# A change to a kernel

A Trainium2 kernel in Tile. Each change is traced through the code before it is run; then its result is given, and at the end why.

## The inputs

From the reference program:

~~~python
D_MODEL = 1024
BATCH = 1
SEQ = 512
DEPTH = 2
HEAD_DIM = 64
A_HEADS = 4
B_HEADS = 6
C_Q_HEADS = 6
C_KV_HEADS = 2
C_GROUP = C_Q_HEADS // C_KV_HEADS
A_W = A_HEADS * HEAD_DIM
B_W = B_HEADS * HEAD_DIM
C_W = C_Q_HEADS * HEAD_DIM
C_KV_W = C_KV_HEADS * HEAD_DIM
Q_BLOCK = 128
BAND_BLOCK = 128
SWA_WINDOW = 128
DILATED_PATTERNS = ((128, 1), (512, 4), (2048, 16))
ROPE_THETA = 10000.0
RMS_EPS = 1e-6
SPLIT_SIZES = (A_W, A_W, A_W, A_HEADS, A_W,
               B_W, B_W, B_W, B_W,
               C_W, C_KV_W, C_KV_W, C_W,
               D_MODEL, D_MODEL, D_MODEL)
IN_COLS = sum(SPLIT_SIZES)
kernel_name = "hybrid_fox_dilated_swa_gated_block"
_drawn_inputs = setup_inputs
def setup_inputs(seed: int = 0) -> dict:
    key = jax.random.key(seed)
    ks = jax.random.split(key, 10)
    f32 = jnp.float32
    x = jax.random.normal(ks[0], (BATCH, SEQ, D_MODEL), f32)
    norm_g = 1.0 + 0.05 * jax.random.normal(ks[1], (DEPTH, D_MODEL), f32)
    w_in = jax.random.normal(ks[2], (DEPTH, D_MODEL, IN_COLS), f32) * D_MODEL ** -0.5
    b_forget = 2.5 + 0.5 * jax.random.normal(ks[3], (DEPTH, A_HEADS), f32)
    sinks = 0.5 * jax.random.normal(ks[4], (DEPTH, C_Q_HEADS), f32)
    w_br_a = jax.random.normal(ks[5], (DEPTH, A_W, D_MODEL), f32) * A_W ** -0.5
    w_br_b = jax.random.normal(ks[6], (DEPTH, B_W, D_MODEL), f32) * B_W ** -0.5
    w_br_c = jax.random.normal(ks[7], (DEPTH, C_W, D_MODEL), f32) * C_W ** -0.5
    w_out = jax.random.normal(ks[8], (DEPTH, D_MODEL, D_MODEL), f32) * D_MODEL ** -0.5
    final_norm_g = 1.0 + 0.05 * jax.random.normal(ks[9], (D_MODEL,), f32)
    return {"x": x, "norm_g": norm_g, "w_in": w_in, "b_forget": b_forget, "sinks": sinks,
            "w_br_a": w_br_a, "w_br_b": w_br_b, "w_br_c": w_br_c, "w_out": w_out,
            "final_norm_g": final_norm_g}
def setup_inputs(seed=0):
    import zlib
    import numpy as np
    out = dict(_drawn_inputs(seed))
    spreads = {}
    factors = {'norm_g': 2.834, 'sinks': 8.0}
    for name, (base, spread) in spreads.items():
        noise = np.random.default_rng([zlib.crc32(name.encode()), seed]).standard_normal(out[name].shape)
        drawn = base * np.exp(spread * noise) if base else spread * noise
        out[name] = __import__('jax').numpy.asarray(drawn.astype(out[name].dtype))
    for name, factor in factors.items():
        out[name] = (out[name] * factor).astype(out[name].dtype)
    return out
~~~

## The kernel

This version passes the check below.

~~~python
from contextlib import ExitStack
import concourse.bass as bass
import concourse.tile as tile
from concourse import mybir
from concourse._compat import with_exitstack
F32 = mybir.dt.float32
F32R = mybir.dt.float32r
AF = mybir.ActivationFunctionType
ALU = mybir.AluOpType
P = 128
S = 512
D = 1024
L = 2
KT = 8
HD = 64
EPS = 1e-6
BIG = 1e30
COL = dict(qa=0, ka=256, va=512, fa=768, za=772, qb=1028, kb=1412, vb=1796, zb=2180,
           qc=2564, kc=2948, vc=3076, zc=3204, ga=3588, gb=4612, gc=5636)
NBR = (2, 3, 3)
CH = 520
RING = 6
def _chunks():
    out = []
    for l in range(L):
        for k in range(KT):
            out.append((("v", l, k), 512))
        for j in range(4):
            out.append((("f", l, j), 520))
        cols = []
        for n, w in (("qa", 2), ("ka", 2), ("za", 2), ("qb", 3), ("kb", 3), ("zb", 3),
                     ("qc", 3), ("kc", 1), ("zc", 3), ("ga", 8), ("gb", 8), ("gc", 8)):
            cols += [COL[n] + P * i for i in range(w)]
        for c in cols:
            for h in range(2):
                out.append((("u", l, c, h), 512))
        for br in range(3):
            for i in range(8):
                out.append((("p", l, br, i), P * NBR[br]))
        for e in range(8):
            for h in range(2):
                out.append((("o", l, e, h), 512))
    return out
def _offsets():
    off, at = {}, 0
    for key, n in _chunks():
        off[key] = (at, n)
        at += P * n
    return off, at
@with_exitstack
def tile_trunk(ctx: ExitStack, tc: tile.TileContext, xT, wpk, gT, gfT, bfg, snk,
               mask_a, mask_b, mask_c, ident_d, upper_d, cos_d, sin_d, out):
    nc = tc.nc
    off, _ = _offsets()
    sb = ctx.enter_context(tc.tile_pool(name="sb", bufs=1))
    pp = ctx.enter_context(tc.tile_pool(name="pp", bufs=1, space=bass.MemoryType.PSUM))
    ctx.enter_context(tc.manual_schedule())
    uid = [0]
    def T(shape, dt, tag, bufs=1):
        uid[0] += 1
        return sb.tile(shape, dt, tag=tag, name=f"{tag}_{uid[0]}", bufs=bufs)
    def PS(tag, bufs):
        uid[0] += 1
        return pp.tile([P, S], F32, tag=tag, name=f"{tag}_{uid[0]}", bufs=bufs)
    def mm_bank():
        return PS("mm", 3)
    def att_bank():
        return PS("att", 4)
    def pv_bank():
        return PS("pv", 1)
    def tmp():
        return T([P, S], F32, "tmp", 5)
    def rd(ap):
        return ap.bitcast(F32)
    def const(src, shape, tag):
        t = T(shape, F32, tag)
        nc.gpsimd.dma_start(t, src)
        return t
    g_sb = T([P, L, KT], F32, "g")
    nc.scalar.dma_start(g_sb, gT)
    x1d = tc.dram_tile([P, KT, S], F32, name="x1d")
    ones = T([P, 1], F32, "ones")
    nc.vector.memset(ones, 1.0)
    items = []
    deferred = []
    def add(pe, post=None, chunks=()):
        items.append((list(chunks), pe, post))
    def defer(fn):
        deferred.append(fn)
    def mm3(ps, wh, wl, xh, xl, first, last):
        nc.tensor.matmul(ps, wh, xh, start=first, stop=False)
        nc.tensor.matmul(ps, wh, xl, start=False, stop=False)
        nc.tensor.matmul(ps, wl, xh, start=False, stop=last)
    def unit(l, col):
        return [("u", l, col, h) for h in range(2)]
    def run_unit(HL, xh, xl):
        ps = mm_bank()
        for k in range(KT):
            wh, wl = HL[k // 4]
            c = (k % 4) * P
            mm3(ps, wh[:, c:c + P], wl[:, c:c + P], xh[k], xl[k], k == 0, k == KT - 1)
        return ps
    XH, XL = [None] * KT, [None] * KT
    st = {}
    def split_x(x, l, k):
        XH[k] = T([P, S], F32R, f"xh{k}")
        XL[k] = T([P, S], F32R, f"xl{k}")
        g = g_sb[:, l, k:k + 1]
        nc.scalar.activation(XH[k], x, AF.Copy, scale=g)
        nc.vector.scalar_tensor_tensor(XL[k], x, g, rd(XH[k]), op0=ALU.mult, op1=ALU.subtract)
    def square_sum(x, k):
        if k == 0:
            st["acc"] = T([P, S], F32, "acc")
            nc.scalar.activation(st["acc"], x, AF.Square)
        else:
            sq = tmp()
            nc.scalar.activation(sq, x, AF.Square)
            nc.gpsimd.tensor_tensor(st["acc"], st["acc"], sq, op=ALU.add)
    def rms_pe(_):
        ps = st["ss"] = pv_bank()
        for tb in range(4):
            nc.tensor.matmul(ps[:, tb:tb + 1], st["acc"][:, tb * P:(tb + 1) * P], ones,
                             start=True, stop=True)
    def rms_post():
        v = T([P, 4], F32, "rv")
        r0 = T([P, 4], F32, "r0")
        t = T([P, 4], F32, "rt")
        r = st["r"] = T([P, 4], F32, "r")
        nc.vector.tensor_scalar(v, st["ss"][:, 0:4], 1.0 / D, EPS, op0=ALU.mult, op1=ALU.add)
        nc.scalar.activation(t, v, AF.Ln)
        nc.scalar.activation(r0, t, AF.Exp, scale=-0.5)
        nc.vector.tensor_tensor(t, v, r0, op=ALU.mult)
        nc.vector.tensor_tensor(t, t, r0, op=ALU.mult)
        nc.vector.tensor_scalar(t, t, -0.5, 1.5, op0=ALU.mult, op1=ALU.add)
        nc.vector.tensor_tensor(r, r0, t, op=ALU.mult)
    def rbc_pe(_):
        ps = st["rb"] = pv_bank()
        for tb in range(4):
            nc.tensor.transpose(ps[:, tb * P:(tb + 1) * P],
                                st["r"][:, tb:tb + 1].to_broadcast([P, P]), st["ident"])
    def rbc_post():
        rbc = st["rbc"] = T([P, S], F32, "rbc")
        nc.scalar.copy(rbc, st["rb"])
        cosr = st["cosr"] = T([P, S], F32, "cosr")
        sinr = st["sinr"] = T([P, S], F32, "sinr")
        nc.vector.tensor_tensor(cosr, st["cos"], rbc, op=ALU.mult)
        nc.gpsimd.tensor_tensor(sinr, st["sin"], rbc, op=ALU.mult)
    def v_item(l, k):
        def pe(HL):
            if k == 0:
                st["vb"] = [att_bank() for _ in range(4)]
            wh, wl = HL[0]
            for tb in range(4):
                xh, xl = XH[k][:, tb * P:(tb + 1) * P], XL[k][:, tb * P:(tb + 1) * P]
                ps = st["vb"][tb]
                nc.tensor.matmul(ps, xh, wh[:, :S], start=k == 0, stop=False)
                nc.tensor.matmul(ps, xh, wl[:, :S], start=False, stop=False)
                nc.tensor.matmul(ps, xl, wh[:, :S], start=False, stop=k == KT - 1)
        add(pe, None, [("v", l, k)])
    def vbc_evac():
        st["VB"] = []
        for tb in range(4):
            t = T([P, 8, P], F32R, f"vb{tb}")
            ps = st["vb"][tb].rearrange("p (h d) -> p h d", h=8)
            r = st["r"][:, tb:tb + 1]
            nc.scalar.activation(t[:, :, :HD], ps, AF.Copy, scale=r)
            nc.vector.scalar_tensor_tensor(t[:, :, HD:], ps, r, rd(t[:, :, :HD]),
                                           op0=ALU.mult, op1=ALU.subtract)
            st["VB"].append(t)
    def va_item(l):
        W = 260
        def one(HL, tb, ps):
            n = 0
            for j in range(4):
                wh, wl = HL[j]
                for kk in range(2):
                    k = 2 * j + kk
                    xh, xl = XH[k][:, tb * P:(tb + 1) * P], XL[k][:, tb * P:(tb + 1) * P]
                    w = slice(kk * W, (kk + 1) * W)
                    nc.tensor.matmul(ps[:, :W], xh, wh[:, w], start=k == 0, stop=False)
                    nc.tensor.matmul(ps[:, :W], xh, wl[:, w], start=False, stop=False)
                    nc.tensor.matmul(ps[:, :W], xl, wh[:, w], start=False, stop=k == KT - 1)
        def pe(HL):
            st["va"] = []
            for tb in range(4):
                ps = att_bank() if tb == 3 else mm_bank()
                one(HL, tb, ps)
                st["va"].append(ps)
        def post():
            st["VA"] = []
            f = st["f"] = T([P, 4, 4], F32, "f")
            for tb in range(4):
                t = T([P, 4, P], F32R, f"va{tb}")
                ps = st["va"][tb]
                p3 = ps[:, :256].rearrange("p (h d) -> p h d", h=4)
                r = st["r"][:, tb:tb + 1]
                nc.vector.scalar_tensor_tensor(f[:, tb, :], ps[:, 256:260], r,
                                               st["bf"][:, 4 * l:4 * l + 4],
                                               op0=ALU.mult, op1=ALU.add)
                nc.scalar.activation(t[:, :, :HD], p3, AF.Copy, scale=r)
                nc.vector.scalar_tensor_tensor(t[:, :, HD:], p3, r, rd(t[:, :, :HD]),
                                               op0=ALU.mult, op1=ALU.subtract)
                st["VA"].append(t)
            e = T([P, 4, 4], F32, "fe")
            nc.scalar.activation(e, f, AF.Abs)
            nc.scalar.activation(e, e, AF.Exp, scale=-1.0)
            nc.scalar.activation(e, e, AF.Ln, bias=1.0)
            lf = st["lf"] = T([P, 4, 4], F32, "lf")
            nc.vector.scalar_tensor_tensor(lf, f, 0.0, e, op0=ALU.min, op1=ALU.subtract)
        return pe, post, [("f", l, j) for j in range(4)]
    def cum_pe(_):
        ps = st["cu"] = pv_bank()
        lf = st["lf"]
        o3 = ps[:, 0:16].rearrange("p (b h) -> p b h", b=4)
        nc.tensor.matmul(ps[:, 0:16], st["upper"], lf.rearrange("p b h -> p (b h)"),
                         start=True, stop=False)
        ob = ones.to_broadcast([P, P])
        for b in range(3):
            n = 3 - b
            nc.tensor.matmul(o3[:, b + 1:4, :], ob, lf[:, b:b + 1, :].to_broadcast([P, n, 4]),
                             start=False, stop=b == 2)
    def cum_post():
        c8 = T([P, 16], F32, "c8")
        ch = T([P, 16], F32R, "ch")
        cc = st["cc"] = T([P, 16, 2], F32, "cc")
        nc.vector.tensor_scalar(c8, st["cu"][:, 0:16], -8.0, None, op0=ALU.mult)
        nc.vector.tensor_copy(ch, c8)
        nc.vector.tensor_copy(cc[:, :, 0], rd(ch))
        nc.vector.tensor_tensor(cc[:, :, 1], c8, rd(ch), op=ALU.subtract)
    def crow_prep(p):
        cb = st["cb"] = T([P, 4, P], F32, "tmp", 5)
        cc = st["cc"].rearrange("p (b h) t -> p b h t", b=4)
        c4 = cb.rearrange("p b (w r) -> p b w r", w=4)
        for n, h in ((0, 2 * p + 1), (2, 2 * p)):
            nc.gpsimd.tensor_copy(c4[:, :, n:n + 2, :],
                                  cc[:, :, h, :].unsqueeze(3).to_broadcast([P, 4, 2, 32]))
    def crow_item(p):
        def pe(_):
            ps = st["cr"] = pv_bank()
            for tb in range(4):
                nc.tensor.transpose(ps[:, tb * P:(tb + 1) * P], st["cb"][:, tb, :], st["ident"])
        def post():
            ps = st["cr"]
            nc.scalar.copy(st["K2", 2 * p][HD:, :], ps[HD:, :])
            nc.scalar.copy(st["K2", 2 * p + 1][:HD, :], ps[:HD, :])
        add(pe, post)
    def qk_tile():
        return T([P, S], F32R, "qk", 12)
    def roped(ps, dst):
        t = tmp()
        nc.vector.tensor_tensor(t, ps, st["cosr"], op=ALU.mult)
        sw = tmp()
        for a, b in ((0, 32), (32, 0), (64, 96), (96, 64)):
            nc.scalar.copy(sw[a:a + 32, :], ps[b:b + 32, :])
        nc.gpsimd.tensor_tensor(sw, sw, st["sinr"], op=ALU.mult)
        nc.gpsimd.tensor_tensor(t, t, sw, op=ALU.add)
        return t
    def plain(ps):
        t = tmp()
        nc.vector.tensor_tensor(t, ps, st["rbc"], op=ALU.mult)
        return t
    def q_fill(t, h, aug):
        for o in range(2):
            a, b = slice(HD * o, HD * o + HD), slice(HD - HD * o, 2 * HD - HD * o)
            q = st["QS", h + o] = qk_tile()
            if aug:
                q2 = st["Q2", h + o] = qk_tile()
                nc.gpsimd.memset(rd(q2[b, :]), 1.0 / 32)
            nc.scalar.copy(q[a, :], t[a, :])
            nc.vector.tensor_tensor(q[b, :], t[a, :], rd(q[a, :]), op=ALU.subtract)
            if aug:
                nc.scalar.copy(q2[a, :], t[a, :])
    def k_fill(t, h, aug):
        for o in range(2):
            a, b = slice(HD * o, HD * o + HD), slice(HD - HD * o, 2 * HD - HD * o)
            kh = st["KH", h + o] = qk_tile()
            k2 = st["K2", h + o] = qk_tile()
            nc.scalar.copy(kh[a, :], t[a, :])
            nc.vector.tensor_tensor(k2[a, :], t[a, :], rd(kh[a, :]), op=ALU.subtract)
            nc.scalar.copy(kh[b, :], t[a, :])
            if not aug:
                nc.gpsimd.tensor_tensor(k2[b, :], t[a, :], rd(kh[a, :]), op=ALU.subtract)
    def qk_item(l, kind, n, h):
        rope = kind[1] != "a"
        d = {}
        def pe(HL):
            d["ps"] = run_unit(HL, XH, XL)
        def post():
            t = roped(d["ps"], None) if rope else plain(d["ps"])
            fill = q_fill if kind[0] == "q" else k_fill
            if rope:
                defer(lambda: fill(t, h, False))
            else:
                fill(t, h, True)
        add(pe, post, unit(l, COL[kind] + P * n))
    def z_item(l, kind, n, pair):
        d = {}
        def pe(HL):
            d["ps"] = run_unit(HL, XH, XL)
        def post():
            zr = tmp()
            nc.vector.scalar_tensor_tensor(zr, d["ps"], 0.25, st["rbc"], op0=ALU.mult, op1=ALU.mult)
            sz = st["sz", pair] = T([P, S], F32, "sz", 2)
            nc.scalar.activation(sz, zr, AF.Tanh, scale=2.0)
            nc.vector.scalar_tensor_tensor(sz, sz, 1.0, zr, op0=ALU.add, op1=ALU.mult)
        add(pe, post, unit(l, COL[kind] + P * n))
    NSB = (2, 2, 3, 4)
    def s_item(l, h):
        d = {}
        band = h >= 10
        def pe(_):
            q = st["QS", h]
            q2 = st["Q2", h] if h < 4 else q
            kv = h if not band else 100 + (h - 10) // 3
            kh, k2 = st["KH", kv], st["K2", kv]
            d["ps"] = []
            def blk(ps, i, a, n):
                qs = slice(i * P, (i + 1) * P)
                nc.tensor.matmul(ps, q[:, qs], kh[:, a:a + n], start=True, stop=False)
                nc.tensor.matmul(ps, q2[:, qs], k2[:, a:a + n], start=False, stop=True)
            if band:
                for b in range(2):
                    bank = att_bank()
                    for j in range(2):
                        i = 2 * b + j
                        blk(bank[:, j * 256:(j + 1) * 256], i, max(0, i - 1) * P, 256)
                    d["ps"] += [bank[:, 0:P] if b == 0 else bank[:, 0:256], bank[:, 256:512]]
            else:
                bank = att_bank()
                blk(bank[:, 0:256], 0, 0, 256)
                blk(bank[:, 256:512], 1, 0, 256)
                d["ps"] += [bank[:, 0:P], bank[:, 256:512]]
                for i, n in ((2, 384), (3, 512)):
                    bank = att_bank()
                    blk(bank[:, :n], i, 0, n)
                    d["ps"].append(bank[:, :n])
        def post():
            pt = st["P"] = T([P, 1280], F32, "P")
            ng = T([P, 4], F32, "ng", 2)
            den = T([P, 4], F32, "den", 2)
            at = 0
            blks = []
            for i in range(4):
                n = d["ps"][i].shape[-1]
                if band:
                    m = st["mc"][:, 256 - n:256]
                    init = st["nsnk"][:, l * 6 + h - 10:l * 6 + h - 9]
                else:
                    m = st["ma" if h < 4 else "mb"][:, 384 - P * i:512]
                    init = 3.0e38
                pb = pt[:, at:at + n]
                nc.vector.tensor_tensor_reduce(pb, d["ps"][i], m, -0.125, init, ALU.add, ALU.min,
                                               accum_out=ng[:, i:i + 1])
                nc.scalar.activation(pb, pb, AF.Exp, bias=ng[:, i:i + 1], scale=-1.0,
                                     accum_out=den[:, i:i + 1])
                blks.append(pb)
                at += n
            es = None
            if band:
                es = T([P, 4], F32, "es", 2)
                nc.scalar.activation(es, ng, AF.Exp, bias=st["snk"][:, l * 6 + h - 10:l * 6 + h - 9])
            def scale():
                if band:
                    nc.vector.tensor_tensor(den, den, es, op=ALU.add)
                nc.vector.reciprocal(den, den)
                for i in range(4):
                    nc.vector.tensor_scalar(blks[i], blks[i], den[:, i:i + 1], None, op0=ALU.mult)
            defer(scale)
        add(pe, post)
    def t_item(h):
        d = {}
        band = h >= 10
        def pe(_):
            pt = st["P"]
            def tr(ps, c, src):
                nc.tensor.transpose(ps[:, c * P:(c + 1) * P], pt[:, src * P:(src + 1) * P], st["ident"])
            if band:
                b0, b1 = att_bank(), att_bank()
                diag = lambda i: 0 if i == 0 else 2 * i
                prev = lambda i: 2 * i - 1
                for c, s in enumerate((diag(3), diag(1), prev(2))):
                    tr(b0, c, s)
                for c, s in enumerate((diag(2), prev(3), diag(0), prev(1))):
                    tr(b1, c, s)
                d["bk"] = [(b0, 384, 128), (b1, 512, 512)]
            else:
                at = (0, 1, 3, 6)
                b0, b1, b2 = att_bank(), att_bank(), att_bank()
                for i in range(4):
                    tr(b0, i, at[i])
                tr(b1, 0, at[3] + 3)
                for i in range(1, 4):
                    tr(b1, i, at[i] + 1)
                for i in range(2, 4):
                    tr(b2, i - 2, at[i] + 2)
                d["bk"] = [(b0, 512, 896), (b1, 512, 128), (b2, 256, 640)]
        def post():
            for bk, n, o in d["bk"]:
                hh = st["PH"][:, o:o + n]
                nc.scalar.copy(hh, bk[:, :n])
                nc.vector.tensor_tensor(st["PL"][:, o:o + n], bk[:, :n], rd(hh), op=ALU.subtract)
        add(pe, post)
    def pv_item(l, h, pair):
        d = {}
        band = h >= 10
        def pe(_):
            ps = d["ps"] = pv_bank()
            if h < 4:
                v = [st["VA"][j][:, h, :] for j in range(4)]
            else:
                n = h - 4 if not band else 6 + (h - 10) // 3
                v = [st["VB"][j][:, n, :] for j in range(4)]
            if band:
                plan = ((0, 768, 0, 256), (2, 512, 256, 256), (1, 256, 128, 256), (3, 0, 256, 256))
            else:
                plan = ((0, 896, 0, 512), (1, 256, 128, 384), (2, 640, 256, 256), (3, 0, 256, 256))
            for w, src in enumerate((st["PH"], st["PL"])):
                for m, (j, o, q, n) in enumerate(plan):
                    nc.tensor.matmul(ps[:, q:q + n], v[j], src[:, o:o + n],
                                     start=w == 0 and m == 0, stop=w == 1 and m == 3)
        def post():
            ps = d["ps"]
            o = h % 2
            if o == 0:
                st["ys"] = T([P, S], F32, "ys", 2)
            ys = st["ys"]
            yl = tmp()
            nc.scalar.copy(yl[:HD, :], ps[HD:, :])
            nc.vector.tensor_tensor(ys[HD * o:HD * o + HD, :], ps[:HD, :], yl[:HD, :], op=ALU.add)
            if o:
                nc.vector.tensor_tensor(ys, ys, st["sz", pair], op=ALU.mult)
                yh = T([P, S], F32R, "y", 10)
                yo = T([P, S], F32R, "y", 10)
                nc.scalar.copy(yh, ys)
                nc.vector.tensor_tensor(yo, ys, rd(yh), op=ALU.subtract)
                st["Y", pair] = (yh, yo)
        add(pe, post)
    def m_item(l, br, i):
        base = (0, 2, 5)[br]
        d = {}
        def pe(HL):
            d["g"] = run_unit(HL, XH, XL)
            ps = d["p"] = mm_bank()
            wh, wl = HL[2]
            n = NBR[br]
            for kk in range(n):
                yh, yo = st["Y", base + kk]
                mm3(ps, wh[:, kk * P:(kk + 1) * P], wl[:, kk * P:(kk + 1) * P], yh, yo,
                    kk == 0, kk == n - 1)
        def post():
            gr = tmp()
            nc.vector.tensor_tensor(gr, d["g"], st["rbc"], op=ALU.mult)
            nc.scalar.activation(gr, gr, AF.Tanh, scale=0.5)
            if br == 0:
                m = st["M", i] = T([P, S], F32, "mg", 8)
                nc.vector.scalar_tensor_tensor(m, gr, 1.0, d["p"], op0=ALU.add, op1=ALU.mult)
                return
            m = st["M", i]
            nc.vector.scalar_tensor_tensor(gr, gr, 1.0, d["p"], op0=ALU.add, op1=ALU.mult)
            if br == 1:
                nc.gpsimd.tensor_tensor(m, m, gr, op=ALU.add)
                return
            nc.vector.tensor_tensor(m, m, gr, op=ALU.add)
            pair = []
            for w in range(2):
                n = 2 * i + w
                pair.append(T([P, S], F32R, "qk", 12) if n < 12 else T([P, S], F32R, "y", 10))
            nc.scalar.copy(pair[0], m)
            nc.vector.tensor_tensor(pair[1], m, rd(pair[0]), op=ALU.subtract)
            st["MH", i], st["ML", i] = pair
        add(pe, post, unit(l, COL["g" + "abc"[br]] + P * i) + [("p", l, br, i)])
    def load_res(l, e):
        t = st["xr", e] = T([P, S], F32, "sz", 2)
        nc.sync.dma_start(t, xT[:, e, :] if l == 0 else x1d[:, e, :])
    def o_item(l, e):
        d = {}
        def pe(HL):
            if e == 0:
                load_res(l, 0)
                load_res(l, 1)
            d["ps"] = run_unit(HL, [st["MH", i] for i in range(8)], [st["ML", i] for i in range(8)])
        def post():
            x1 = tmp() if l == 0 else T([P, S], F32, f"xh{e}")
            nc.vector.tensor_tensor(x1, d["ps"], st["xr", e], op=ALU.add)
            if e + 2 < 8:
                load_res(l, e + 2)
            if l == 0:
                nc.sync.dma_start(x1d[:, e, :], x1)
                split_x(x1, 1, e)
            else:
                st["X2", e] = x1
            square_sum(x1, e)
        add(pe, post, [("o", l, e, h) for h in range(2)])
    xs = [T([P, S], F32, "mg", 8) for _ in range(KT)]
    def start_x(k):
        nc.scalar.dma_start(xs[k], xT[:, k, :])
    def add_list(*its):
        for f in its:
            f()
    def layer(l):
        if l == 0:
            for k in range(KT):
                v_item(0, k)
        pe, post, ch = va_item(l)
        add(lambda _: rms_pe(_), rms_post)
        def va_pe(HL):
            vbc_evac_done = []
            pe(HL)
        add(lambda _: None, vbc_evac)
        add(va_pe, post, ch)
        add(rbc_pe, rbc_post)
        qk_item(l, "qa", 0, 0)
        add(cum_pe, lambda: (cum_post(), crow_prep(0)))
        qk_item(l, "ka", 0, 0)
        crow_item(0)
        qk_item(l, "qa", 1, 2)
        def Sx(h):
            s_item(l, h)
        def Tx(h):
            t_item(h)
        def Vx(h):
            pv_item(l, h, h // 2)
        def K(kind, n, h):
            qk_item(l, kind, n, h)
        def Z(kind, n, pair):
            z_item(l, kind, n, pair)
        def M(br, i):
            m_item(l, br, i)
        fill_b = {
            0: [lambda: Z("za", 0, 0)],
            1: [lambda: (add(lambda _: None, lambda: crow_prep(1)), K("ka", 1, 2), crow_item(1))],
            2: [lambda: K("kb", 0, 4)],
            3: [lambda: K("qb", 1, 6)],
            4: [lambda: Z("zb", 0, 2)],
            5: [lambda: K("qb", 2, 8), lambda: K("kb", 2, 8)],
            6: [lambda: M(0, 1), lambda: M(0, 2)],
            7: [lambda: K("kc", 0, 100)],
            8: [lambda: K("qc", 0, 10), lambda: M(0, 4)],
            9: [lambda: K("qc", 1, 12)],
            10: [lambda: M(0, 5)],
            11: [lambda: M(0, 6), lambda: Z("zc", 0, 5)],
            12: [lambda: M(1, 0), lambda: M(1, 1)],
            13: [lambda: M(1, 2)],
            14: [lambda: M(1, 4)],
            15: [lambda: M(1, 6)],
        }
        fill_a = {
            1: [lambda: K("qb", 0, 4)],
            2: [lambda: Z("za", 1, 1)],
            3: [lambda: None],
            4: [lambda: K("kb", 1, 6)],
            5: [lambda: M(0, 0)],
            6: [lambda: None],
            7: [lambda: Z("zb", 1, 3)],
            8: [lambda: M(0, 3)],
            9: [lambda: Z("zb", 2, 4)],
            10: [lambda: K("qc", 2, 14)],
            11: [lambda: M(0, 7)],
            12: [lambda: Z("zc", 1, 6)],
            13: [lambda: Z("zc", 2, 7)],
            14: [lambda: M(1, 3)],
            15: [lambda: M(1, 5)],
        }
        for h in range(16):
            if h:
                Tx(h - 1)
                add_list(*fill_a.get(h, []))
                Vx(h - 1)
            Sx(h)
            add_list(*fill_b.get(h, []))
        Tx(15)
        M(1, 7)
        Vx(15)
        for i in range(8):
            M(2, i)
        if l == 0:
            o_item(0, 0)
            for e in range(1, 8):
                o_item(0, e)
                v_item(1, e - 1)
            v_item(1, 7)
        else:
            for e in range(8):
                o_item(l, e)
    for l in range(L):
        layer(l)
    def final_post():
        rbc_post_simple()
        for e in range(8):
            o = tmp()
            nc.vector.scalar_tensor_tensor(o, st["X2", e], st["gf"][:, e:e + 1], st["rbc"],
                                           op0=ALU.mult, op1=ALU.mult)
            nc.sync.dma_start(out[:, e, :], o)
    def rbc_post_simple():
        rbc = st["rbc"] = T([P, S], F32, "rbc")
        nc.scalar.copy(rbc, st["rb"])
    add(rms_pe, rms_post)
    add(rbc_pe, final_post)
    seq = [c for it in items for c in it[0]]
    raw, hl = {}, {}
    ptr = dict(dma=0, split=0)
    def dma_to(n):
        while ptr["dma"] < min(n, len(seq)):
            i = ptr["dma"]
            o, w = off[seq[i]]
            t = raw[i] = T([P, CH], F32, "raw", RING)
            nc.sync.dma_start(t[:, :w], bass.AP(tensor=wpk.tensor, offset=wpk.offset + o,
                                                ap=[[w, P], [1, w]]))
            ptr["dma"] += 1
    def split_to(n):
        while ptr["split"] < min(n, len(seq)):
            i = ptr["split"]
            w = off[seq[i]][1]
            h = T([P, CH], F32R, "wh", RING)
            lo = T([P, CH], F32R, "wl", RING)
            r = raw.pop(i)
            nc.scalar.copy(h[:, :w], r[:, :w])
            eng = nc.vector if i < 4 else nc.gpsimd
            eng.tensor_tensor(lo[:, :w], r[:, :w], rd(h[:, :w]), op=ALU.subtract)
            hl[i] = (h, lo)
            ptr["split"] += 1
    start_x(0)
    dma_to(2)
    start_x(1)
    for k in range(2, KT):
        start_x(k)
    dma_to(RING)
    st["ident"] = const(ident_d, [P, P], "ident")
    st["upper"] = const(upper_d, [P, P], "upper")
    st["cos"] = const(cos_d, [P, S], "cos")
    st["sin"] = const(sin_d, [P, S], "sin")
    st["bf"] = const(bass.AP(tensor=bfg.tensor, offset=bfg.offset, ap=[[0, P], [1, 4 * L]]), [P, 4 * L], "bf")
    st["snk"] = const(bass.AP(tensor=snk.tensor, offset=snk.offset, ap=[[0, P], [1, 6 * L]]), [P, 6 * L], "snk")
    st["ma"] = const(mask_a, [P, S], "ma")
    st["mb"] = const(mask_b, [P, S], "mb")
    st["mc"] = const(mask_c, [P, 256], "mc")
    st["gf"] = const(gfT, [P, KT], "gf")
    split_x(xs[0], 0, 0)
    split_to(1)
    split_x(xs[1], 0, 1)
    split_to(2)
    square_sum(xs[0], 0)
    nsnk = st["nsnk"] = T([P, 6 * L], F32, "nsnk")
    st["PH"] = T([P, 1408], F32R, "PH")
    st["PL"] = T([P, 1408], F32R, "PL")
    pos = 0
    for n, (chunks, pe, post) in enumerate(items):
        split_to(pos + len(chunks))
        dma_to(ptr["split"] + RING)
        pe([hl.pop(i) for i in range(pos, pos + len(chunks))])
        if n < KT - 1:
            if n + 2 < KT:
                split_x(xs[n + 2], 0, n + 2)
            square_sum(xs[n + 1], n + 1)
        if n == 2:
            nc.vector.tensor_scalar(nsnk, st["snk"], -1.0, None, op0=ALU.mult)
            nc.gpsimd.memset(rd(st["PH"][:, :P]), 0.0)
            nc.gpsimd.memset(rd(st["PL"][:, :P]), 0.0)
        look = pos + RING if chunks else pos + RING
        split_to(look)
        dma_to(ptr["split"] + RING)
        pos += len(chunks)
        run, deferred[:] = list(deferred), []
        for f in run:
            f()
        if post:
            post()
    for f in deferred:
        f()
def _consts():
    import numpy as np
    q = np.arange(P)[:, None]
    dist = 384 + q - np.arange(S)[None, :]
    f = np.float32
    ma = np.where(dist >= 0, 0.0, -BIG).astype(f)
    mult = (dist <= 128).astype(np.int64) + (dist % 4 == 0) + (dist % 16 == 0)
    mb = np.where((dist >= 0) & (mult > 0), 8.0 * np.log(np.maximum(mult, 1)), -BIG).astype(f)
    dc = 128 + q - np.arange(256)[None, :]
    mc = np.where((dc >= 0) & (dc <= 127), 0.0, -BIG).astype(f)
    inv = (10000.0 ** (-np.arange(0, HD, 2) / HD)).astype(f)
    ang = inv[:, None] * np.arange(S, dtype=f)[None, :]
    c, s = np.cos(ang), np.sin(ang)
    cos = np.concatenate([c, c, c, c]).astype(f)
    sin = np.concatenate([-s, s, -s, s]).astype(f)
    return dict(mask_a=ma, mask_b=mb, mask_c=mc, ident=np.eye(P, dtype=f),
                upper=np.triu(np.ones((P, P), f)), cos=cos, sin=sin)
def _pack(w_in, w_br, w_out):
    import numpy as np
    off, total = _offsets()
    flat = np.empty(total, w_in.dtype)
    def block(a):
        n, c = a.shape[0] // P, a.shape[1]
        return a.reshape(n, P, c).transpose(1, 0, 2).reshape(-1)
    for key, (o, n) in off.items():
        kind, l = key[:2]
        if kind == "v":
            r = slice(P * key[2], P * key[2] + P)
            a = np.concatenate([w_in[l, r, COL["vb"]:COL["vb"] + 384], w_in[l, r, COL["vc"]:COL["vc"] + 128]], 1)
        elif kind == "f":
            a = w_in[l, 256 * key[2]:256 * key[2] + 256, COL["va"]:COL["va"] + 260]
        elif kind == "u":
            a = w_in[l, 512 * key[3]:512 * key[3] + 512, key[2]:key[2] + P]
        elif kind == "p":
            a = w_br[key[2]][l, :, P * key[3]:P * key[3] + P]
        else:
            a = w_out[l, 512 * key[3]:512 * key[3] + 512, P * key[2]:P * key[2] + P]
        flat[o:o + P * n] = block(a)
    return flat
def kernel(x, norm_g, w_in, b_forget, sinks, w_br_a, w_br_b, w_br_c, w_out, final_norm_g):
    import numpy as _np
    import concourse.bacc as _bacc
    import concourse.tile as _tile
    from concourse.bass_utils import run_bass_kernel_spmd as _run
    x, norm_g, w_in, b_forget, sinks, w_br_a, w_br_b, w_br_c, w_out, final_norm_g = (
        _np.asarray(a) for a in (x, norm_g, w_in, b_forget, sinks, w_br_a, w_br_b, w_br_c, w_out, final_norm_g))
    arrays = dict(
        xT=x[0].T.reshape(KT, P, S).transpose(1, 0, 2),
        wpk=_pack(w_in, (w_br_a, w_br_b, w_br_c), w_out),
        gT=norm_g.reshape(L, KT, P).transpose(2, 0, 1),
        gfT=final_norm_g.reshape(KT, P).T,
        bfg=b_forget.reshape(-1),
        snk=sinks.reshape(-1),
    )
    arrays.update(_consts())
    nc = _bacc.Bacc("TRN2", target_bir_lowering=False, num_devices=1)
    feed, args = {}, []
    for name, a in arrays.items():
        a = _np.ascontiguousarray(a)
        feed[f"in_{name}_dram"] = a
        args.append(nc.dram_tensor(f"in_{name}_dram", a.shape, mybir.dt.from_np(a.dtype), kind="ExternalInput").ap())
    args.append(nc.dram_tensor("out_0_dram", (P, KT, S), F32, kind="ExternalOutput").ap())
    with _tile.TileContext(nc) as tc:
        tile_trunk(tc, *args)
    r = _run(nc, [feed], core_ids=[0])
    o = r.results[0]["out_0_dram"]
    return o.transpose(1, 0, 2).reshape(D, S).T.reshape(1, S, D)
~~~

## The check

Each version is built for the chip and then run in the instruction-level simulator with its race detector on. The run must end, and the outputs must be finite and agree with the reference within bounds. A version can fail by a data race, a semaphore race, a deadlock, NaN or inf, wrong values, a read of memory that it has not written, or a refusal by the build. The simulator fills memory that was never written with NaN and refuses most reads of bytes that still belong to an earlier tile. Tile gives a tile its slot at its first write; tiles of one tag take their slots in the order in which the code first writes them, while other ready work may be reordered; a deadlock over slots is found when the kernel is built.

## Change 1, to the kernel above

~~~diff
--- before.py
+++ after.py
@@ -512,8 +512,8 @@
         qk_item(l, "qa", 0, 0)
         add(cum_pe, lambda: (cum_post(), crow_prep(0)))
         qk_item(l, "ka", 0, 0)
+        z_item(l, "za", 0, 0)
         crow_item(0)
-        qk_item(l, "qa", 1, 2)
         def Sx(h):
             s_item(l, h)
         def Tx(h):
@@ -526,51 +526,56 @@
             z_item(l, kind, n, pair)
         def M(br, i):
             m_item(l, br, i)
-        fill_b = {
-            0: [lambda: Z("za", 0, 0)],
-            1: [lambda: (add(lambda _: None, lambda: crow_prep(1)), K("ka", 1, 2), crow_item(1))],
-            2: [lambda: K("kb", 0, 4)],
-            3: [lambda: K("qb", 1, 6)],
-            4: [lambda: Z("zb", 0, 2)],
-            5: [lambda: K("qb", 2, 8), lambda: K("kb", 2, 8)],
-            6: [lambda: M(0, 1), lambda: M(0, 2)],
-            7: [lambda: K("kc", 0, 100)],
-            8: [lambda: K("qc", 0, 10), lambda: M(0, 4)],
-            9: [lambda: K("qc", 1, 12)],
-            10: [lambda: M(0, 5)],
-            11: [lambda: M(0, 6), lambda: Z("zc", 0, 5)],
-            12: [lambda: M(1, 0), lambda: M(1, 1)],
-            13: [lambda: M(1, 2)],
-            14: [lambda: M(1, 4)],
-            15: [lambda: M(1, 6)],
-        }
-        fill_a = {
-            1: [lambda: K("qb", 0, 4)],
-            2: [lambda: Z("za", 1, 1)],
-            3: [lambda: None],
-            4: [lambda: K("kb", 1, 6)],
-            5: [lambda: M(0, 0)],
-            6: [lambda: None],
-            7: [lambda: Z("zb", 1, 3)],
-            8: [lambda: M(0, 3)],
-            9: [lambda: Z("zb", 2, 4)],
-            10: [lambda: K("qc", 2, 14)],
-            11: [lambda: M(0, 7)],
-            12: [lambda: Z("zc", 1, 6)],
-            13: [lambda: Z("zc", 2, 7)],
-            14: [lambda: M(1, 3)],
-            15: [lambda: M(1, 5)],
+        def A1k():
+            add(lambda _: None, lambda: crow_prep(1))
+            K("ka", 1, 2)
+            crow_item(1)
+        plan = {
+            "b0": [lambda: K("qa", 1, 2)],
+            "a1": [lambda: Z("za", 1, 1)],
+            "b1": [A1k],
+            "a2": [lambda: K("qb", 0, 4)],
+            "b2": [lambda: K("kb", 0, 4)],
+            "a3": [lambda: Z("zb", 0, 2)],
+            "b3": [lambda: K("qb", 1, 6)],
+            "a4": [lambda: K("kb", 1, 6)],
+            "b4": [lambda: Z("zb", 1, 3)],
+            "a5": [lambda: M(0, 0)],
+            "b5": [lambda: K("qb", 2, 8)],
+            "a6": [lambda: K("kb", 2, 8)],
+            "b6": [lambda: M(0, 1)],
+            "a7": [lambda: M(0, 2)],
+            "b7": [lambda: K("kc", 0, 100)],
+            "a8": [lambda: M(0, 3)],
+            "b8": [lambda: K("qc", 0, 10)],
+            "a9": [lambda: Z("zb", 2, 4)],
+            "b9": [lambda: K("qc", 1, 12), lambda: Z("zc", 0, 5)],
+            "a10": [lambda: M(0, 4)],
+            "b10": [lambda: K("qc", 2, 14)],
+            "a11": [lambda: M(0, 5)],
+            "b11": [lambda: M(0, 6)],
+            "a12": [lambda: M(0, 7)],
+            "b12": [lambda: M(1, 0)],
+            "a13": [lambda: Z("zc", 1, 6)],
+            "b13": [lambda: M(1, 1)],
+            "a14": [lambda: M(1, 2)],
+            "b14": [lambda: Z("zc", 2, 7)],
+            "a15": [lambda: M(1, 3)],
+            "b15": [lambda: M(1, 4)],
+            "a16": [lambda: M(1, 5)],
+            "b16": [lambda: M(1, 6), lambda: M(1, 7)],
         }
         for h in range(16):
             if h:
                 Tx(h - 1)
-                add_list(*fill_a.get(h, []))
+                add_list(*plan[f"a{h}"])
                 Vx(h - 1)
             Sx(h)
-            add_list(*fill_b.get(h, []))
+            add_list(*plan[f"b{h}"])
         Tx(15)
-        M(1, 7)
+        add_list(*plan["a16"])
         Vx(15)
+        add_list(*plan["b16"])
         for i in range(8):
             M(2, i)
         if l == 0:
~~~

### Trace

1. Hunks in order.
 - Prologue: `z_item(l, "za", 0, 0)` now precedes `crow_item(0)`, and `qk_item(l, "qa", 1, 2)` leaves it. Touches tags `sz`, `tmp`, `qk`, `mm` and the weight chunk order.
 - `fill_a`/`fill_b` become `plan`, with new places for many of the K, Z and M items. Touches `qk` (12 slots), `sz` (2), `y` (10), `mg` (8), `mm` (3).
 - The loop reads `plan[f"a{h}"]` and `plan[f"b{h}"]`.
 - Tail: `Tx(15); M(1,7); Vx(15)` becomes `Tx(15)`, a16 = M(1,5), `Vx(15)`, b16 = M(1,6) and M(1,7).

2. Names and coverage. Keys a1..a15 and b0..b15 exist for the loop, and a16 and b16 for the tail. M(0,i): a5, b6, a7, a8, a10, a11, b11, a12, all eight. M(1,i): b12, b13, a14, a15, b15, a16, b16 twice, all eight. All Z and K items appear once. Weights are addressed through `off[seq[i]]`, and `seq` is built from `items`, so a new order still pops the right chunks.

3. Prologue. Is `cb` (tag `tmp`, 5 slots) still held when other `tmp` tiles come? Between `crow_prep(0)` and `crow_item(0)` there are ka's `t` and za's `zr`: three in all, under five. `st["K2", 0]` and `st["K2", 1]` come from ka's immediate fill before `crow_item(0)` copies into them. `st["rbc"]` precedes za. Nothing is missing.

4. `qk` by hand, tiles numbered by first write, slot = number mod 12 in the tightest reading.
 - qa0 1-4, ka0 5-8, qa1 (b0) 9-12.
 - ka1 (b1, after S1) 13-16 takes 1-4, whose QS and Q2 tiles are dead after S1.
 - qb0 (a2, filled in V1) 17-18 takes 5-6; ka0 is dead.
 - kb0 (b2, filled in T2) 19-22 takes 7, 8, 9, 10; 9 and 10 hold QS and Q2 of head 2, last read in S2, already emitted.
 - qb1 (b3, filled in T3) takes 11-12, head 3, dead after S3.
 - kb1 (a4, filled in V3) takes 1-4, ka1, dead after S3.
 - qb2 (b5) takes 5-6, heads 4 and 5, after S5; kb2 (a6, filled in V5) takes 7-10, kb0, dead after S5.
 - kc0 (b7) 35-38 takes 11, 12, 1, 2 after S7; qc0 3-4, qc1 5-6 after S9, qc2 7-8.
 - M(2,0..5) write 12 tiles after S15. Each reuse has its last reader emitted earlier, and each S finds its Q and K filled.

5. `sz`, two slots. Pair 2 at a3 (before V2) takes pair 0, last read in V1. Pair 3 at b4 takes pair 1, read in V3, emitted. Pair 4 at a9 takes pair 2 (V5). Pair 5 at b9 takes pair 3 (V7). Pair 6 at a13 takes pair 4 (V9). Pair 7 at b14 takes pair 5 (V11). `load_res` then takes pairs 6 and 7 after V15. All are in order.

6. Deferred work. Is S's `scale` run before T transposes `P`? The loop runs `deferred` after the next item's `pe`. Every b-list holds an item, so `scale` lands there, ahead of T(h). At b1 the first item is the empty one carrying `crow_prep(1)`, which serves as well.

7. `y`, ten slots. Each odd V writes two: `yh = T([P, S], F32R, "y", 10)` and `yo`. Pairs 0-4 (V1, V3, V5, V7, V9) fill all ten. Readers by `base = (0, 2, 5)[br]`: M(0,*) reads pairs 0 and 1, M(1,*) reads 2, 3, 4, M(2,*) reads 5, 6, 7.
 - V11 writes pair 5: M(0,7) at a12 is emitted just before V11, so pair 0 can be released.
 - V13 writes pair 6 over pair 1, also finished.
 - V15 writes pair 7. Pairs 2, 3, 4 are held (six slots) until M(1,7), and pairs 5 and 6 hold four until M(2,*). That is ten of ten. Before the change M(1,7) came before `Vx(15)`; now M(1,6) and M(1,7) follow it.
 So `nc.scalar.copy(yh, ys)` in V15's post asks for an eleventh tile while the release of pair 2 depends on M(1,7), which comes later.

8. Can M(1,7) nevertheless run ahead on TensorE while ScalarE waits at `yh`? The weights: V15 has no chunks, and `split_to(pos + RING)` comes before its post, so the six chunks of M(1,6) and M(1,7) are split already. The weights do not block it. V15's own matmuls do not wait for its post either.

9. The banks: `mm_bank()` gives three. M(1,5) is evacuated by its own post before V15. M(1,6) takes two (`d["g"]`, `d["p"]`), and M(1,7)'s `run_unit` takes the third. M(1,7)'s `d["p"]`, the bank for exactly the matmuls that read pairs 2-4, needs a bank of M(1,6) back. That needs `nc.vector.tensor_tensor(gr, d["g"], ...)` in M(1,6)'s post. VectorE holds before it, from V15's post, `nc.vector.tensor_tensor(yo, ys, rd(yh), ...)`, which needs `yh`. The Trainium skill's PSUM page gives ScalarE and VectorE strict FIFO queues, so that post cannot pass a waiting `yo` as long as the build keeps code order on them.

10. The cycle: `yh` waits for pair 2's release, that for M(1,7)'s projection matmuls, those for a bank from M(1,6)'s post, that for `yo` on VectorE, and `yo` for `yh`. ScalarE closes a second one, since M(1,6)'s Tanh stands behind `yh`, and M(1,6)'s `d["p"]` is freed only after that Tanh. Could a reordering put M(1,6)'s post first? The kernel enters `tc.manual_schedule()`, whose body is not printed; its name points to code order. Only free reordering of VectorE and ScalarE work would escape.

11. Other places: `mg` keeps eight tiles, each M(0,i) before its M(1,i) and M(2,i). `att` and `pv` use keeps its S, T, V order. No new operand, shape or engine appears.

12. Weighing: `qk`, `sz`, `tmp` and the fills close. The `y` ring does not: V15 needs an eleventh live tile while two of its holders' readers stand after it, and the three `mm` banks and in-order engines close the cycle, already in layer 0. The forecast is a deadlock over slots, expected at build.

Verdict before the run: it deadlocks (chance of passing: 6 in 100).

### Result

The version deadlocked.

~~~text
DeadlockException: Deadlock detected!
Tile y_750_3397 (needed by I-3399, InstTensorCopy from kernel.py::434) is waiting for a slot of tag 'y' of pool 'sb' (bufs=10); all of that tag's slots are held by y_386_1696, y_387_1697, y_463_2041, y_464_2042, y_541_2406, y_542_2407, y_614_2737, y_615_2738, y_682_3067, y_683_3068.
Tile raw_763_3488 (needed by I-3489, InstDMACopy from kernel.py::612) is waiting for a slot of tag 'raw' of pool 'sb' (bufs=6); all of that tag's slots are held by raw_733_3316, raw_734_3318, raw_735_3320, raw_746_3387, raw_747_3389, raw_748_3391.
Tile mm_756_3466 (needed by I-3467, InstMatmult from kernel.py::91) is waiting for a slot of tag 'mm' of pool 'pp' (bufs=3); all of that tag's slots are held by mm_752_3401, mm_753_3426, mm_755_3441.
If the tiles on a line above must be live at the same time, raise bufs= for their tag or give some of them another tag.
  line 737, in kernel: with _tile.TileContext(nc) as tc:
~~~

## Trying a fix

Steps 7 to 10 found it. y_750 is the `yh` of `Vx(15)`; its ten listed holders are pairs 2 to 6; mm_756 is the `d["p"]` of M(1,7). The fault is b16's place, so its list must precede `Vx(15)`.

~~~diff
--- before.py
+++ after.py
@@ -575,6 +575,6 @@
         Tx(15)
         add_list(*plan["a16"])
+        add_list(*plan["b16"])
         Vx(15)
-        add_list(*plan["b16"])
         for i in range(8):
             M(2, i)
~~~

All reads of pairs 2, 3 and 4 now precede `Vx(15)`, so six `y` slots come free: two for pair 7, four for M(2,6) and M(2,7). Three M items in a row need two `mm` banks each, as the M(2,i) run already does, and their posts no longer stand behind `yh`. `PH` and `sz` pair 7 merely wait longer. A fault in layer 1 could still be hidden, but its rings repeat those of layer 0. Chance of passing: 93 in 100.

The patched version passed the check.

The run confirms that moving b16's list cures the deadlock at build and leaves no second failure in this check; the patched version was not run on a chip. Only this order is changed. That the whole list must precede `Vx(15)` was too strong: by the count of step 9, one M item alone behind it finds its two banks without a post that stands behind `yh`, so moving either item would likely do; that was not run. What the patch gives up is M(1,6) and M(1,7) as fill between `Vx(15)` and M(2,0); M(2,0)'s gate matmuls still stand before its own read of pair 7. The rest of change 1 stays, and the code shows no second such place.

## Why change 1 failed

The deciding rule is that a slot is reused only after its last reader; it comes from the code and the message. The Trainium skill's PSUM page adds that the VectorE and ScalarE queues are strict FIFO, which closes the way round as long as the build keeps code order on them.

Before the change, M(1,7) stood ahead of `Vx(15)`, and that order protected the ring. The `raw` line likely follows from the same wait: M(2,0)'s splits stand on ScalarE behind `yh`.

On a chip. The build stops while the instructions are being ordered, so no program exists and nothing reaches a chip.

The trace in hindsight. The forecast was right, and by the true cause. Step 7 decided it, and steps 8 to 10 closed the ways out; the message's `mm` line fits step 9.

Step 10 rested on the unprinted body of `tc.manual_schedule()`; the result settles that no reordering escaped in this build. Step 8's claim that M(1,7)'s chunks were already split agrees with the held `raw` tiles, which by code order belong to M(2,0) and M(2,1). The trace did not foresee the `raw` line. The patched version, which changes only the place of b16's list, passes, and that bears out step 7.

To carry over. When a change moves the last reader of a ring's tiles behind a new writer of that ring, count live tiles at that writer. Then check whether the reader can run ahead, given its PSUM banks and the in-order engines that free them.
